# A change to a kernel

A Trainium2 kernel in raw Bass. Each change is traced through the code before it is run; then its result is given, and at the end why.

## The inputs

From the reference program:

~~~python
D_MODEL = 1024
BATCH = 1
SEQ = 512
DEPTH = 1
DEC_BATCH = 1
DEC_SEQ = 64
PAST_LEN = 512
CHUNK = 64
MIX_WIDTH = D_MODEL
R_WIDTH = MIX_WIDTH // 2
R_HEAD = 64
R_HEADS = R_WIDTH // R_HEAD
DECAY_LORA = 64
AAA_LORA = 64
GATE_LORA = 128
R_PROJ = 3 * R_WIDTH + DECAY_LORA + AAA_LORA + GATE_LORA
R_GN_EPS = R_HEAD * 1e-5
M_WIDTH = MIX_WIDTH - R_WIDTH
M_HEADDIM = 64
M_HEADS = M_WIDTH // M_HEADDIM
M_GROUPS = 2
M_STATE = 64
CONV_W = 4
CONV_DIM = M_WIDTH + 2 * M_GROUPS * M_STATE
M_PROJ = M_WIDTH + CONV_DIM + M_HEADS
IN_PROJ = R_PROJ + M_PROJ
N_KEYS = 128
N_EXPERTS = N_KEYS * N_KEYS
P_HEADS = 8
P_QDIM = 256
P_TOPK = 16
PEER_BLOCK = 256
NORM_EPS = 1e-6
kernel_name = 'hymba_rwkv7_mamba2_peer_stream_step'
~~~

The reference program's inputs, by name, type and shape:

~~~text
x_prompt: float32 [1, 512, 1024]
x_sample: float32 [1, 64, 1024]
state_rwkv_shift: float32 [1, 1, 1792]
state_rwkv_wkv: float32 [1, 1, 8, 64, 64]
state_mamba_conv: float32 [1, 1, 3, 768]
state_mamba_ssm: float32 [1, 1, 8, 64, 64]
norm1_w: float32 [1, 1024]
w_in: float32 [1, 1024, 3080]
rwkv_mu: float32 [1, 1792]
rwkv_w0: float32 [1, 512]
rwkv_w2: float32 [1, 64, 512]
rwkv_a0: float32 [1, 512]
rwkv_a2: float32 [1, 64, 512]
rwkv_g2: float32 [1, 128, 512]
rwkv_k_k: float32 [1, 512]
rwkv_k_a: float32 [1, 512]
rwkv_r_k: float32 [1, 8, 64]
rwkv_ln_w: float32 [1, 512]
rwkv_ln_b: float32 [1, 512]
mamba_conv_w: float32 [1, 4, 768]
mamba_conv_b: float32 [1, 768]
mamba_dt_bias: float32 [1, 8]
mamba_A_log: float32 [1, 8]
mamba_D: float32 [1, 8]
mamba_norm_w: float32 [1, 512]
w_out: float32 [1, 1024, 1024]
norm2_w: float32 [1, 1024]
peer_w_q: float32 [1, 1024, 2048]
peer_sub_keys: float32 [1, 2, 128, 128]
peer_u: float32 [1, 16384, 1024]
peer_v: float32 [1, 16384, 1024]
final_norm_w: float32 [1024]
~~~

## The kernel

This version passes the check below. Parts that the changes do not touch are left out, as marked.

~~~python
from contextlib import ExitStack
import numpy as np
import concourse.bass as bass
from concourse import mybir
F32 = mybir.dt.float32
F32R = mybir.dt.float32r
U32 = mybir.dt.uint32
ALU = mybir.AluOpType
ACT = mybir.ActivationFunctionType
AX_X = mybir.AxisListType.X
P = 128
D_MODEL = 1024
# ... lines 13 to 20 left out
HD = 64
R_PROJ = 1792
CONV_DIM = 768
CONV_W = 4
RT = R_PROJ // P
XT_ = CONV_DIM // P
# ... lines 27 to 30 left out
TOPK = 16
# ... lines 32 to 34 left out
DECAY_SCALE = -float(np.exp(-0.5))
LOWEST = -3.0e38
RWIN = SEQ + 1 + DEC_SEQ
XWIN = SEQ + CONV_W - 1 + DEC_SEQ
# ... lines 39 to 45 stand in the diff
G_STEPS = TOK // (2 * TB)
AHEAD5 = 2 * G_STEPS
AHEAD4 = 38
NH = NG - (AHEAD4 + AHEAD5) // JJ
# ... lines 50 to 57 stand in the diff
    s = np.arange(P)[:, None]
    t = np.arange(P)[None, :]
    c[:, C_ID:C_ID + P] = s == t
    c[:, C_ONE:C_ONE + P] = 1
    c[:, C_TRI:C_TRI + P] = s <= t
    c[:, C_REV:C_REV + P] = s > t
    mid = (s <= HD - 1)
# ... lines 65 to 76 stand in the diff
def bc(ap, axis, shape):
    return ap.unsqueeze(axis).broadcast_to(shape)
def three_products(pe, out, ah, al, bh, bl, first, last):
    pe.matmul(out, ah, bh, start=first, stop=False)
    pe.matmul(out, ah, bl, start=False, stop=False)
    return pe.matmul(out, al, bh, start=False, stop=last)
class Acts:
    def __init__(self, core, ctx, name, x=None):
        self.x = core.sb(name + "_x", [P, DT, TOK], ctx=ctx) if x is None else x
        self.hi = core.sb(name + "_hi", [P, DT, TOK], F32R, ctx=ctx)
        self.lo = core.sb(name + "_lo", [P, DT, TOK], F32R, ctx=ctx)
# ... lines 88 to 90 left out
        self.psum = ctx.enter_context(nc.psum_tensor("banks", [P, 8, 512], F32))
        self.ident = self.sb("ident", [P, P])
# ... lines 93 to 97 left out
    def sb(self, name, shape, dt=F32, ctx=None):
        return (ctx or self.ctx).enter_context(self.nc.sbuf_tensor(name, shape, dt))
# ... lines 100 to 107 left out
        self.eng = eng
# ... lines 109 to 113 left out
class Gemm:
    def __init__(self, core, ctx, name, acts, count, dram, banks=(0, 1, 2, 3)):
        self.acts = acts
        self.core, self.count, self.dram, self.banks = core, count, dram, banks
# ... lines 118 to 121 left out
        self.high = core.sem(name + "_high")
        self.low = core.sem(name + "_low")
        self.done = core.sem(name + "_done")
        self.taken = core.sem(name + "_taken")
    def load(self, sp, c):
        if c >= 3:
            sp.wait_ge(self.low, c - 2)
        sp.dma_start(self.raw[:, c % 3, :], self.dram[c]).then_inc(self.loaded[c % 3], 16)
    def split_high(self, act, c):
# ... lines 131 to 133 left out
        act.activation(self.wh[:, c % 2, :], self.raw[:, c % 3, :], ACT.Copy).then_inc(self.high, 1)
    def split_low(self, pool, c):
        pool.wait_ge(self.high, c + 1)
# ... lines 137 to 155 left out
    def __init__(self, core, ctx, name, acts, which, halves, bank, sq=None):
        self.acts = acts
        self.core, self.which, self.halves, self.b = core, which, halves, bank
# ... lines 159 to 163 left out
        self.squared, self.summed, self.meaned, self.rooted, self.scaled, self.high, self.low = core.norm_sems
        self.b8, self.b9 = which * DT, which * (DT + 1)
    def make_room(self):
        core, ctx, name = self.core, self.ctx, self.name
        self.mean = core.sb(name + "_mean", [P, TOK], ctx=ctx)
        self.root = core.sb(name + "_root", [P, TOK], ctx=ctx)
        self.inv = core.sb(name + "_inv", [P, TOK], ctx=ctx)
# ... lines 171 to 215 left out
        self.cst = core.sb("shape_constants", [P, C_N], ctx=ctx)
# ... lines 217 to 222 left out
        for dst, src in ((self.cst[:, :], a["consts"]), (self.rows[:, :, :], a["rows"]),
                         (self.heads_row[:, :], a["mamba_D"]), (self.w2[:, :], a["w2"]), (self.g2[:, :], a["g2"])):
            sp.dma_start(dst, src).then_inc(self.loaded, 16)
def project_in(core, following):
    nc, a = core.nc, core.a
    with ExitStack() as ctx:
# ... lines 229 to 239 left out
        cst = par[:, 3 * RT + XT_ * (CONV_W + 1):].rearrange("p (x k) -> p x k", k=CONV_W - 1)
# ... lines 241 to 248 left out
        zeroed = core.sem("pads_zeroed")
# ... lines 250 to 257 left out
        with nc.Block() as block:
            @block.sync
            def _(sp):
# ... lines 261 to 270 left out
                for c in range(NCT - 1):
# ... lines 272 to 275 left out
                    if c < RT:
                        sp.wait_ge(mixed, c + 1)
                        dst = a["pm"][:, c, :]
                    elif c < RT + XT_:
                        sp.wait_ge(silued, c - RT + 1)
                        dst = a["xbc"][:, c - RT, :]
                    else:
                        sp.wait_ge(gemm.taken, c + 1)
                        dst = a["z"][:, c - RT - XT_, :]
# ... lines 285 to 307 left out
            def _(act):
# ... lines 309 to 324 left out
                for c in range(NCT):
                    act.wait_ge(gemm.done, c + 1)
                    a0, a1 = gemm.out(c, 0), gemm.out(c, 1)
# ... lines 328 to 336 left out
                    elif c < RT + XT_:
# ... lines 338 to 345 left out
                        act.activation(row[:, g + SEQ + g:], a1[:, n1:], ACT.Copy).then_inc(gemm.taken, 1)
                        if x >= 1:
                            silu(x - 1)
                    elif c < RT + XT_ + ZT:
# ... lines 350 to 353 left out
                        act.activation(out[:, c % 3, HALF:TOK], a1, ACT.Silu).then_inc(gemm.taken, 1)
                    else:
                        act.activation(dts[:, 0, 0:HALF], a0[0:8, :], ACT.Identity, bias=dtp[:, 0:1]).then_inc(dtc, 1)
                        act.activation(dts[:, 0, HALF:], a1[0:8, :], ACT.Identity, bias=dtp[:, 0:1]).then_inc(gemm.taken, 1)
# ... lines 358 to 364 left out
            def _(dve):
# ... lines 366 to 369 left out
                dve.wait_ge(zeroed, 2)
                for c in range(RT):
# ... lines 372 to 377 left out
                    dve.scalar_tensor_tensor(out=out[:, c % 3, 0:RWIN], in0=tmp[:, 0, 0:RWIN], scalar=mu[:, c:c + 1],
                                             in1=row[:, 1:], op0=ALU.mult, op1=ALU.add).then_inc(mixed, 1)
                    dve.wait_ge(mixed, c + 1)
                for x in range(XT_):
# ... lines 382 to 392 left out
                    dve.scalar_tensor_tensor(out=tmp[:, 1, :], in0=row[:, 3:3 + XWIN], scalar=cw[:, x, 3:4],
                                             in1=tmp[:, 0, :], op0=ALU.mult, op1=ALU.add).then_inc(conved, 1)
# ... lines 395 to 398 left out
                link(dve.tensor_scalar(dts[:, 0, :], dts[:, 0, :], 0.0, None, ALU.max))
                link(dve.tensor_tensor(dto[:, 0, :], dts[:, 0, :], dts[:, 1, :], ALU.add))
# ... lines 401 to 419 stand in the diff
        one = {
            "A1": [("k", "act"), ("w", "dve"), ("a", "dve"), ("r", "act"), ("v", "act"), ("g", "act"),
                   ("mb", "act"), ("mx", "act"), ("mz", "act")],
# ... lines 423 to 438 stand in the diff
class Banks:
    def __init__(self, core, jobs):
        self.core = core
        self.done = core.sem("banks_done")
# ... lines 443 to 448 left out
    def start(self, pe, name, i):
        n = self.number[name, i]
        if n >= 8:
            pe.wait_ge(*self.order[n - 8])
        return self.core.bank(n)
    def finish(self, ins):
        ins.then_inc(self.done, 1)
    def get(self, eng, name, i):
        n = self.number[name, i]
        eng.wait_ge(self.done, n + 1)
        return self.core.bank(n)
    def took(self, ins, name, i):
        ins.then_inc(self.order[self.number[name, i]][0], 1)
    def wait_taken(self, eng, name, i):
        eng.wait_ge(*self.order[self.number[name, i]])
def mix(core, params, om):
    nc, a = core.nc, core.a
    with ExitStack() as ctx:
        def sb(name, *shape, dt=F32):
            return core.sb(name, list(shape), dt, ctx)
        cst, rows, heads_row, w2, g2 = params.cst, params.rows, params.heads_row, params.w2, params.g2
# ... lines 470 to 473 left out
        dec2 = sb("decay_cols", P, 2, 4, 2)
        kk, km = sb("kk", P, HEADS, HD), sb("k_mod", P, HEADS, HD)
# ... lines 476 to 484 stand in the diff
        os_ = sb("o_tok", P, HEADS, HD)
# ... lines 486 to 508 left out
        zeroed = core.sem("states_zeroed")
# ... lines 510 to 513 left out
        x_rdy, xt_rdy = core.sem("inv_first"), core.sem("invT_first")
# ... lines 515 to 556 left out
        def run_parts(parts):
            for part, i in tile_parts():
                if part in parts:
                    parts[part](i, *TILES[i])
# ... lines 561 to 570 left out
        with nc.Block() as block:
            @block.sync
            def _(sp):
                def load(i):
                    tok, T, rc, xc = TILES[i]
                    for dst, src in ((pm_in[:, i % 2, :, 0:T], a["pm"][:, :, rc:rc + T]),
# ... lines 577 to 579 left out
                        sp.dma_start(dst, src).then_inc(rows_in[i % 2], 16)
# ... lines 581 to 591 left out
                sp.dma_start(a["ssm_out"][:, 1], ht[:, 4, :, :]).then_inc(stored, 16)
                sp.wait_ge(stored, 64)
# ... lines 594 to 600 stand in the diff
                def turned(name, i, T, srcs):
                    o = b.start(pe, name, i)
                    for n, src in enumerate(srcs):
                        ins = pe.transpose(o[0:T, n * P:n * P + src.shape[0]], src,
                                           ident[0:src.shape[0], 0:src.shape[0]])
                    b.finish(ins)
                def four(name, i, T, lhs, rhs):
                    o = b.start(pe, name, i)
                    for q in range(4):
                        ins = pe.matmul(o[0:T, q * T:(q + 1) * T], lhs(q), rhs(q), start=True, stop=True)
                    b.finish(ins)
                def a1(i, tok, T, rc, xc):
# ... lines 613 to 630 left out
                def a2(i, tok, T, rc, xc):
# ... lines 632 to 648 left out
                    for g in range(2):
                        o = b.start(pe, f"cb{g}", i)
                        gs = slice(g * HD, (g + 1) * HD)
                        b.finish(pe.matmul(o[0:T, 0:T], xbi[gs, 4], xbi[gs, 5], start=True, stop=True))
                def a4(i, tok, T, rc, xc):
# ... lines 654 to 659 stand in the diff
                        pe.wait_ge(hats, 4 * i + n + 1)
                        o = b.start(pe, name, i)
                        for q in range(4):
# ... lines 663 to 686 stand in the diff
                                pe.wait_ge(x_rdy, 2 * i + e + 1)
# ... lines 688 to 701 stand in the diff
                            for g in range(2):
                                gs = slice(g * HD, (g + 1) * HD)
                                o = b.start(pe, f"yo{g}", i)
                                b.finish(pe.matmul(o[0:T, 0:4 * HD], xbi[gs, 5], ht[gs, frm[i], :, :],
                                                   start=True, stop=True))
                        if n == 2:
                            pe.wait_ge(l_rdy, 2 * (i + 1))
                            pe.wait_ge(xdt_rdy, 2 * (i + 1))
                            o = b.start(pe, "yd", i)
                            for h in range(HEADS):
                                ins = pe.matmul(o[0:T, h * HD:(h + 1) * HD], seg2[0:T, i % 2, h, 0:T],
                                                xdt2[0:T, i % 2, h, :], start=True, stop=True)
                            b.finish(ins)
                        if n == 3:
                            o = b.start(pe, "st", i)
                            for g in range(2):
                                gs = slice(g * HD, (g + 1) * HD)
                                ins = pe.matmul(o[gs, 0:4 * HD], mbt2[0:T, i % 2, gs], xw2[0:T, i % 2, 4 * g:4 * g + 4, :],
# ... lines 720 to 725 stand in the diff
                    pe.wait_ge(s0d_rdy, 2 * (i + 1))
                    cols = [slice(h * HD, (h + 1) * HD) for h in range(HEADS)]
                    def pair_state(o, lhs, q, first):
                        pe.matmul(o[0:T, q * P:(q + 1) * P], lhs[:, q, 0:T],
# ... lines 730 to 741 left out
                    for e in range(2):
                        b.wait_taken(pe, f"ak{e}", i)
# ... lines 744 to 754 left out
                    for q in range(4):
                        pair_state(o, rT, q, q == 0)
                    for h in range(HEADS):
                        pick(o, rk, vt, h, False, False)
                    so = b.start(pe, "s", i)
# ... lines 760 to 766 stand in the diff
                    b.wait_taken(pe, "u", i)
                    for e in range(2):
                        b.wait_taken(pe, f"rb{e}", i)
# ... lines 770 to 773 left out
                def outs(name, i, T, src):
                    flat = src[:, :, :].rearrange("p h d -> p (h d)")
                    o = b.start(pe, name, i)
                    for q in range(4):
                        ins = pe.transpose(o[:, q * T:(q + 1) * T], flat[0:T, q * P:(q + 1) * P], ident[0:T, 0:T])
                    b.finish(ins)
# ... lines 780 to 787 stand in the diff
                def take(name, i, dst, cols, func=ACT.Copy, **kw):
                    src = b.get(act, name, i)[0:dst.shape[0], 0:cols]
                    if len(dst.shape) == 3:
                        src = src.rearrange("p (h d) -> p h d", d=dst.shape[2])
                    b.took(act.activation(dst, src, func, **kw), name, i)
                def a1(i, tok, T, rc, xc):
# ... lines 794 to 809 left out
                def a2(i, tok, T, rc, xc):
# ... lines 811 to 822 left out
                def a4(i, tok, T, rc, xc):
                    for g in range(2):
                        b.wait_taken(act, f"cst{g}", i)
                        sg = seg2[0:T, i % 2, 4 * g:4 * g + 4, 0:T]
                        act.activation(sg, sg, ACT.Exp).then_inc(seg_exp, 1)
                def b1(i, tok, T, rc, xc):
                    b_fence(act, i)
# ... lines 830 to 842 stand in the diff
                    return run
                def b5(i, tok, T, rc, xc):
# ... lines 845 to 848 left out
                    take("u", i, us[0:T], 512)
                    take("o", i, os_[0:T], 512)
                def c2(i, tok, T, rc, xc):
                    act.wait_ge(gnorm_in, i + 1)
# ... lines 853 to 865 stand in the diff
                def row(n, T):
                    return rows[0:T, n, :].rearrange("p (h d) -> p h d", d=HD)
                def per_head(ap, T):
                    return bc(ap, 2, [T, HEADS, HD])
                def a1(i, tok, T, rc, xc):
# ... lines 871 to 873 left out
                    TT(t0[0:T], kk[0:T], kk[0:T], ALU.mult).then_inc(ksq, 1)
                def a2(i, tok, T, rc, xc):
                    b.wait_taken(pool, "mb", i)
                    pool.tensor_copy(dab[0:T, :, 0:T], bc(mbt2[0:T, i % 2, P + 8:P + 16], 2, [T, HEADS, T])).then_inc(dab_rdy, 1)
                    b.wait_taken(pool, "mx", i)
                    TT(xdt2[0:T, i % 2], mxt2[0:T, i % 2], per_head(mbt2[0:T, i % 2, P:P + 8], T), ALU.mult).then_inc(xdt_rdy, 1)
                def a3(i, tok, T, rc, xc):
# ... lines 881 to 883 left out
                    TT(t1[0:T], t1[0:T], row(4, T), ALU.mult).then_inc(bonus, 1)
                    pool.wait_ge(cse, 3 * (i + 1))
                    pool.wait_ge(xdt_rdy, 2 * i + 1)
                    TT(xw2[0:T, i % 2], xdt2[0:T, i % 2], per_head(ecs2[0:T, i % 2, 1, :], T), ALU.mult).then_inc(xdt_rdy, 1)
                def b1(i, tok, T, rc, xc):
# ... lines 889 to 896 stand in the diff
                        TT(x, x, bc(cst[0:T, C_TRI:C_TRI + T], 1, [T, 4, T]), ALU.mult).then_inc(rk_rdy, 1)
                def l1(i, tok, T, rc, xc):
                    TT(t2[0:T], mxt2[0:T, i % 2], per_head(heads_row[0:T, :], T), ALU.mult).then_inc(skip, 1)
                def y2(i, tok, T, rc, xc):
# ... lines 901 to 905 left out
                    TT(t2[0:T], ym[0:T], ym[0:T], ALU.mult).then_inc(ysq, 1)
                def l5(i, tok, T, rc, xc):
# ... lines 908 to 910 left out
                    TT(ym[0:T], ym[0:T], row(7, T), ALU.mult).then_inc(om_rdy, 1)
                def b5(i, tok, T, rc, xc):
                    if i:
                        pool.wait_ge(or_rdy, i)
                    pool.wait_ge(bonus_sum, i + 1)
                    TT(t4[0:T], vt2[0:T, i % 2], per_head(bonus2[0:T, i % 2, :], T), ALU.mult).then_inc(bonus_v, 1)
# ... lines 917 to 928 stand in the diff
                def h3(ap):
                    return ap.rearrange("p (h d) -> p h d", d=HD)
                def per_head(ap, T):
# ... lines 932 to 937 stand in the diff
                    a_fence(dve, i)
                    for n, name in enumerate(("w", "a")):
                        o = b.get(dve, name, i)[0:T, :]
                        b.took(TT(wa[0:T, n, :], o, rows[0:T, n, :], ALU.add), name, i)
                def a2(i, tok, T, rc, xc):
                    dve.wait_ge(ksq, i + 1)
                    dve.tensor_reduce(small[0:T, 0, :], t0[0:T], AX_X, ALU.add).then_inc(knorm_in, 1)
# ... lines 945 to 948 left out
                    STT(out=km[0:T], in0=t0[0:T], scalar=1.0, in1=kt[0:T], op0=ALU.add, op1=ALU.mult).then_inc(kmod, 1)
                    dve.wait_ge(kmod, i + 1)
                def a2b(i, tok, T, rc, xc):
# ... lines 952 to 957 left out
                def a3(i, tok, T, rc, xc):
# ... lines 959 to 964 left out
                    TT(h3(bh2[0:T, i % 2, :]), t0[0:T], eneg[0:T], ALU.mult).then_inc(hats, 1)
                    TT(h3(kh2[0:T, i % 2, :]), km[0:T], eneg[0:T], ALU.mult).then_inc(hats, 1)
                def a4(i, tok, T, rc, xc):
# ... lines 968 to 975 left out
                    dve.tensor_reduce(bonus2[0:T, i % 2, :], t1[0:T], AX_X, ALU.add).then_inc(bonus_sum, 1)
                def a5(i, tok, T, rc, xc):
                    b.wait_taken(dve, "dec", i)
                    b.wait_taken(dve, "r", i)
                    if i:
                        b.wait_taken(dve, "rT", i - 1)
                    STT(out=h3(ah[0:T, :]), in0=kk[0:T], scalar=-1.0, in1=eexc[0:T], op0=ALU.mult, op1=ALU.mult).then_inc(hats, 1)
                    TT(h3(rh[0:T, :]), rt[0:T], einc[0:T], ALU.mult).then_inc(hats, 1)
                    for g in range(2):
# ... lines 985 to 987 left out
                        TT(sg, sg, bc(cb[0:T, g, 0:T], 1, [T, 4, T]), ALU.mult).then_inc(l_rdy, 1)
                def b1(i, tok, T, rc, xc):
                    b_fence(dve, i)
                    for e in range(2):
# ... lines 992 to 1017 stand in the diff
                                                   t2[0:T].rearrange("p (g h) d -> p g (h d)", g=2), AX_X, ALU.add))
                            TS(msmall[0:T, 2, 0:2], msmall[0:T, 1, 0:2], 1.0 / 256, NORM_EPS, ALU.mult,
                               ALU.add).then_inc(mnorm_in, 1)
                        if n == 5:
                            dve.wait_ge(mnorm, i + 1)
                            dve.reciprocal(msmall[0:T, 1, 0:2], msmall[0:T, 3, 0:2]).then_inc(yinv, 1)
                    return run
                def y1(i, tok, T, rc, xc):
# ... lines 1026 to 1029 left out
                def y2(i, tok, T, rc, xc):
# ... lines 1031 to 1033 left out
                def y3(i, tok, T, rc, xc):
# ... lines 1035 to 1038 left out
                def b5(i, tok, T, rc, xc):
                    o = b.get(dve, "s", i)[:, 0:4 * HD]
                    dve.wait_ge(s0d_rdy, 2 * (i + 1))
                    for e in range(2):
                        es = slice(e * HD, (e + 1) * HD)
# ... lines 1044 to 1046 left out
                    TT(st[:, into[i]], t5[:], bc(dec2[:, i % 2, :, 1], 2, [P, 4, HD]), ALU.mult).then_inc(states, 1)
                def c1(i, tok, T, rc, xc):
# ... lines 1049 to 1055 left out
                    link(dve.tensor_reduce(small_b[0:T, 2, :], t1[0:T], AX_X, ALU.add))
                    TS(small_b[0:T, 4, :], small_b[0:T, 2, :], 1.0 / HD, GN_EPS, ALU.mult, ALU.add).then_inc(gnorm_in, 1)
                def c3(i, tok, T, rc, xc):
                    dve.wait_ge(gnorm, i + 1)
# ... lines 1060 to 1066 stand in the diff
    with ExitStack() as ctx:
        gemm = Gemm(core, ctx, "wout", acts, DT, a["w_out"])
        om = acts.x
        x_in = [core.sem(f"res_in{n}") for n in range(4)]
        high, low, added = core.sem("o_high"), core.sem("o_low"), core.sem("res_added")
        with nc.Block() as block:
            @block.sync
            def _(sp):
# ... lines 1075 to 1077 left out
                for n in range(4):
                    sp.wait_ge(low, 2 * n + 2)
# ... lines 1080 to 1096 left out
            def _(act):
                for dt in range(DT):
                    if dt == 2:
                        gemm.split_high(act, 0)
                    act.activation(acts.hi[:, dt, :], om[:, dt, :], ACT.Copy).then_inc(high, 1)
# ... lines 1102 to 1107 left out
            def _(dve):
                for dt in range(DT):
                    dve.wait_ge(high, dt + 1)
                    dve.tensor_tensor(acts.lo[:, dt, :], om[:, dt, :], acts.hi[:, dt, :].bitcast(F32),
                                      ALU.subtract).then_inc(low, 1)
# ... lines 1113 to 1128 left out
def route(core, norm, gemm, jobs, sel, numbers):
    nc, a = core.nc, core.a
    with ExitStack() as ctx:
        def sb(name, *shape, dt=F32):
            return core.sb(name, list(shape), dt, ctx)
# ... lines 1134 to 1143 left out
        sc = sb("scores", P, 2, NT, N_KEYS)
# ... lines 1145 to 1153 left out
        rk = sb("pick_rank", P, 2, NT, TOPK, dt=U32)
# ... lines 1155 to 1159 left out
        ranked, zeroed = core.sem("ranked"), core.sem("scores_zeroed")
# ... lines 1161 to 1163 left out
        with nc.Block() as block:
# ... lines 1165 to 1195 left out
            def _(pe):
                def scores(c):
                    pe.wait_ge(gemm.taken, job_of_q[c] + 1)
                    if c >= 2:
                        pe.wait_ge(s_taken, c - 1)
                    for n, (tok, T, _, _) in enumerate(TILES):
                        bank = core.bank(4 + 2 * (c % 2) + n // 4)
                        ins = pe.matmul(bank[0:T, (n % 4) * P:(n % 4 + 1) * P], qT[:, c % 2, tok:tok + T],
                                        keys[:, c % 2, :], start=True, stop=True)
                    ins.then_inc(s_done, 1)
# ... lines 1206 to 1258 left out
            def _(dve):
# ... lines 1260 to 1292 left out
                for h in range(P_HEADS):
# ... lines 1294 to 1300 left out
                    c4 = cand[:, :, :].rearrange("p n (a b) -> p n a b", a=TOPK)
# ... lines 1302 to 1321 left out
        self.hi = core.sb("u_high", [P, 2, DT * P], F32R, ctx=ctx)
        self.lo = core.sb("u_low", [P, 2, DT * P], F32R, ctx=ctx)
        self.loaded = [core.sem(f"u_in{n}") for n in range(2)]
        self.high, self.low = core.sem("u_high_done"), core.sem("u_low_done")
# ... lines 1326 to 1335 left out
def spread_gates(core, acts, u, sel, iota):
    nc, a = core.nc, core.a
    with ExitStack() as ctx:
# ... lines 1339 to 1366 left out
        with nc.Block() as block:
            @block.sync
            def _(sp):
# ... lines 1370 to 1374 left out
                def send_gates(it, b):
                    sp.wait_ge(staged, it * PER + (8 * (b + 1) + BANKS))
                    dst = a["gates"][:, :, bass.ds(it * (2 * TB) + b * TB, TB), :].rearrange("g p t j -> p g (t j)")
# ... lines 1378 to 1431 left out
            def _(act):
# ... lines 1433 to 1444 left out
                with act.Fori(0, steps) as it:
                    for g in range(LEAD):
                        gate(it, g)
                    for g in range(PER):
# ... lines 1449 to 1456 left out
                        if g in SPLIT:
# ... lines 1458 to 1460 left out
                            act.activation(uh[:, s], u.raw[:, s, 0], ACT.Copy).then_inc(u_high, 1)
# ... lines 1462 to 1493 left out
def experts(core, acts, u, following):
    nc, a = core.nc, core.a
    with ExitStack() as ctx:
        def sb(name, *shape, dt=F32):
            return core.sb(name, list(shape), dt, ctx)
# ... lines 1499 to 1518 left out
        def groups(whole, loaded, before=None, after=None, align=None):
            def run(eng):
                if before:
# ... lines 1522 to 1534 stand in the diff
                if after:
                    after(eng)
            return run
        def load_gates(sp, g, par):
            sp.dma_start(gates[:, par], a["gates"][bass.ds(g, 1)].rearrange("o p t j -> p (o t) j")).then_inc(g_in[par], 16)
        def load_v(sp, g, first):
            for q in range(4):
                if not first:
                    sp.wait_ge(v_low, (g - 1) * 4 + q + 1)
                sp.dma_start(v_raw[:, q], a["v"][bass.ds(g, 1), :, q].rearrange("o p n -> p (o n)")).then_inc(v_in[q], 16)
        def sp_whole(sp, g, par, first, last):
            for s in range(2):
                if not first:
                    sp.wait_ge(u.low, (g - 1) * JJ + 2 * s + 2)
# ... lines 1549 to 1565 left out
        def split_v_high(act, g, q):
            act.wait_ge(v_in[q], g * 16 + 16)
            act.wait_ge(out_done, g * OUTS + 4 * q + 4 + OUTS)
            act.activation(vh[:, q], v_raw[:, q], ACT.Copy).then_inc(v_high, 1)
# ... lines 1570 to 1572 left out
        def hidden(pe, g):
            for jj in range(JJ):
                n = g * JJ + jj
                pe.wait_ge(u.low, n + 1)
# ... lines 1577 to 1695 left out
def finish(core, norm):
    nc, a = core.nc, core.a
    stored = core.sem("y_stored")
    norm.make_room()
    with nc.Block() as block:
        @block.sync
        def _(sp):
            for dt in range(DT):
                sp.wait_ge(norm.scaled, norm.b9 + dt + 2)
                sp.dma_start(a["y"][:, dt, :], norm.y[:, dt, :]).then_inc(stored, 16)
            sp.wait_ge(stored, 16 * DT)
        @block.scalar
        def _(act):
            norm.act_root(act)
        @block.vector
        def _(dve):
            norm.dve(dve)
def build(nc, a):
    with ExitStack() as ctx:
        core = Core(nc, ctx, a)
# ... lines 1716 to 1802 left out
    return tuple(np.ascontiguousarray(o) for o in outs)
~~~

## The check

Each version is built for the chip and then run in the instruction-level simulator with its race detector on. The run must end, and the outputs must be finite and agree with the reference within bounds. A version can fail by a data race, a semaphore race, a deadlock, NaN or inf, wrong values, a read of memory that it has not written, or a refusal by the build. The simulator fills memory that was never written with NaN and refuses most reads of bytes that still belong to an earlier tile.

## Change 1, to the kernel above

~~~diff
--- before.py
+++ after.py
@@ -39,7 +39,8 @@
 TILES = [(0, P, 0, 0), (P, P, P, P), (2 * P, P, 2 * P, 2 * P), (3 * P, P, 3 * P, 3 * P),
          (SEQ, DEC_SEQ, SEQ + 1, SEQ + CONV_W - 1)]
 NT = len(TILES)
-LEVELS = 7
+LEVELS = 6
+HALF_T = 64
 JJ = 4
 NG = N_KEYS // JJ
 TB = 32
@@ -50,8 +51,9 @@
 KEY4, KEY5 = NH * JJ, NH * JJ + AHEAD4
 FETCH = 256
 C_ID, C_ONE, C_TRI, C_REV, C_DINC, C_DEXC = (P * n for n in range(6))
-C_MS, C_LT0, C_LEV = (P * n for n in range(6, 9))
-C_DCOL = C_LEV + P * LEVELS
+C_MS = P * 6
+C_MSB, C_IDB, C_LTB, C_LEV = (P * 7 + HALF_T * n for n in range(4))
+C_DCOL = C_LEV + HALF_T * LEVELS
 C_N = C_DCOL + 2
 def shape_constants():
     c = np.zeros((P, C_N), np.float32)
@@ -65,12 +67,16 @@
     c[:, C_DINC:C_DINC + P] = DECAY_SCALE * ((s <= t).astype(np.float32) - mid)
     c[:, C_DEXC:C_DEXC + P] = DECAY_SCALE * ((s < t).astype(np.float32) - mid)
     c[:, C_MS:C_MS + P] = s < t
+    s, t = s % HALF_T, np.arange(HALF_T)[None, :]
+    c[:, C_MSB:C_MSB + HALF_T] = s < t
+    c[:, C_IDB:C_IDB + HALF_T] = s == t
     for n in range(LEVELS):
         b = 1 << n
-        m = ((s // (2 * b) == t // (2 * b)) & (s // b > t // b)) | (s == t)
-        c[:, C_LEV + P * n:C_LEV + P * (n + 1)] = m if n else m & (s != t)
+        low = (s // (2 * b) == t // (2 * b)) & (s // b > t // b)
+        c[:, C_LEV + HALF_T * n:C_LEV + HALF_T * (n + 1)] = (low | (s == t)) if n else low
         if n == 0:
-            c[:, C_LT0:C_LT0 + P] = m.T
+            high = (s // 2 == t // 2) & (t > s)
+            c[:, C_LTB:C_LTB + HALF_T] = high | (s == t)
     c[:, C_DCOL] = DECAY_SCALE * mid[:, 0]
     c[:, C_DCOL + 1] = DECAY_SCALE * (~mid[:, 0])
     return c
@@ -401,19 +407,20 @@
                 dve.tensor_scalar(dto[:, 1, :], dto[:, 0, :], dtp[:, 2:3], -1.0, ALU.mult, ALU.mult).then_inc(dtv, 1)
 def tile_parts():
     parts = [(name, 0) for name in ("A1", "A2", "A2b", "A3", "A4", "A5")]
-    between = {1: ("C1", "Y1", "A1"), 2: ("C2", "A2", "Y2", "A2b"), 3: ("C3", "A3", "Y3"), 4: ("A4", "C4"), 5: ("A5",)}
+    between = {1: ("C1", "Y1", "S1", "A1"), 2: ("C2", "A2", "Y2", "A2b", "S2"), 3: ("C3", "A3", "Y3", "S3"),
+               4: ("A4", "C4"), 5: ("A5",)}
     for i in range(NT):
         parts.append(("B1", i))
         for n in range(1, last_level(i) + 1):
             parts.append((f"L{n}", i))
             for name in between.get(n, ()):
-                j = i + {"A": 1, "Y": 0, "C": -1}[name[0]]
+                j = i + {"A": 1, "Y": 0, "S": 0, "C": -1}[name[0]]
                 if 0 <= j < NT:
                     parts.append((name, j))
         parts.append(("B5", i))
     return parts + [(f"C{n}", NT - 1) for n in range(1, 5)]
 def last_level(i):
-    return LEVELS - 1 if TILES[i][1] == P else LEVELS - 2
+    return LEVELS if TILES[i][1] == P else LEVELS - 1
 def mixer_jobs():
     jobs = []
     for part, i in tile_parts():
@@ -423,16 +430,18 @@
             "A2": [("cinc", "act"), ("cexc", "act"), ("dec", "act"), ("cs", "dve"), ("cb0", "dve"), ("cb1", "dve")],
             "A4": [("cst0", "dve"), ("cst1", "dve")],
             "B1": [("bT", "act"), ("kT", "act"), ("aT", "act"), ("rT", "act")]
-                  + [(f"{name}{e}", "dve") for name in ("ab", "m", "ak", "rb") for e in range(2)]
-                  + [("rk0", "act"), ("rk1", "act")],
+                  + [(f"{name}{e}", "dve") for name in ("ab", "m") for e in range(2)]
+                  + [(f"al{e}", "act") for e in range(2) if TILES[i][1] == P],
+            "S1": [("ak0", "dve"), ("ak1", "dve")],
+            "S2": [("rb0", "dve"), ("rb1", "dve")],
+            "S3": [("rk0", "act"), ("rk1", "act")],
             "B5": [("y", "act"), ("om", "act"), ("u", "act"), ("o", "act"), ("s", "dve")],
             "C4": [("or", "act")],
         }.get(part, [])
         if part[0] == "L":
             n = int(part[1])
-            one = [(f"q{n}{e}", "dve") for e in range(2)]
-            for e in range(2):
-                one += [(f"x{n}{e}", "act")] * (n < last_level(i)) + [(f"t{n}{e}", "act")]
+            one = [(f"q{n}{e}", "dve" if n < LEVELS else "act") for e in range(2)]
+            one += [(f"x{n}{e}", "act") for e in range(2)]
             one += {1: [("yo0", "dve"), ("yo1", "dve")], 2: [("yd", "dve")], 3: [("st", "dve")]}.get(n, [])
         jobs += [(name, i, taker) for name, taker in one]
     return jobs
@@ -476,9 +485,11 @@
         bh2, kh2 = (sb(n, P, 2, R_WIDTH) for n in ("b_hat", "k_hat"))
         ah, rh = (sb(n, P, R_WIDTH) for n in ("a_hat", "r_hat"))
         bT, kT, aT, rT = (sb(n, P, 4, P) for n in ("b_hatT", "k_hatT", "a_hatT", "r_hatT"))
-        mT, ak, rb, rk = (sb(n, P, 2, 4, P) for n in ("mT", "akT", "rbT", "rkT"))
-        xx, xt = sb("inv", P, 2, 4, P), sb("invT", P, 2, 4, P)
-        pq = sb("level", P, 2, 4, P)
+        ak, rb, rk = (sb(n, P, 2, 4, P) for n in ("akT", "rbT", "rkT"))
+        mT, mL = sb("mT_blocks", P, 2, 4, HALF_T), sb("mT_corner", HALF_T, 2, 4, HALF_T)
+        inv = sb("inv_blocks", P, 2, 2, 4, HALF_T)
+        xt = sb("invT", P, 2, 4, P)
+        pq = sb("level", P, 2, 4, HALF_T)
         s0d = sb("s_mid_pairs", P, 4, 2, HD)
         st = sb("wkv_states", P, 5, 4, HD)
         us = sb("u_sol", P, HEADS, HD)
@@ -594,7 +605,7 @@
             @block.tensor
             def _(pe):
                 pe.wait_ge(par_in, 7 * 16)
-                pe.wait_ge(zeroed, 3)
+                pe.wait_ge(zeroed, 4)
                 ident = core.ident
                 def rows_of(i, T):
                     return (x[:, i % 2, :, 0:T] for x in (pm_in, xbc_in, z_in, dt_in))
@@ -654,6 +665,33 @@
                     pe.wait_ge(dab_rdy, i + 1)
                     for g in range(2):
                         four(f"cst{g}", i, T, lambda h: dab[0:T, 4 * g + h, 0:T], lambda h: cst[0:T, C_TRI:C_TRI + T])
+                def scores(name, i, T, lhs, rhs):
+                    o = [b.start(pe, f"{name}{e}", i) for e in range(2)]
+                    for q in range(4):
+                        for e in range(2):
+                            es = slice(e * HD, (e + 1) * HD)
+                            ins = pe.matmul(o[e][0:T, q * T:(q + 1) * T], lhs[es, q, 0:T], rhs[es, q, 0:T],
+                                            start=True, stop=True)
+                            if q == 3:
+                                b.finish(ins)
+                def blocks(name, i, T, lhs, rhs):
+                    o = [b.start(pe, f"{name}{e}", i) for e in range(2)]
+                    for q in range(4):
+                        for e in range(2):
+                            es = slice(e * HD, (e + 1) * HD)
+                            for d in range(T // HALF_T):
+                                ds = slice(d * HALF_T, (d + 1) * HALF_T)
+                                ins = pe.matmul(o[e][ds, q * HALF_T:(q + 1) * HALF_T], lhs[es, q, ds], rhs[es, q, ds],
+                                                start=True, stop=True)
+                            if q == 3:
+                                b.finish(ins)
+                def by_block(o, T, lhs, rhs, at=0):
+                    for q in range(4):
+                        for d in range(T // HALF_T):
+                            ds = slice(d * HALF_T, (d + 1) * HALF_T)
+                            ins = pe.matmul(o[ds, at + q * HALF_T:at + (q + 1) * HALF_T], lhs[ds, q, :], rhs[ds, q, :],
+                                            start=True, stop=True)
+                    return ins
                 def b1(i, tok, T, rc, xc):
                     b_fence(pe, i)
                     for n, (name, src) in enumerate((("bT", bh2[:, i % 2]), ("kT", kh2[:, i % 2]), ("aT", ah), ("rT", rh))):
@@ -663,24 +701,27 @@
                             ins = pe.transpose(o[:, q * T:(q + 1) * T], src[0:T, q * P:(q + 1) * P], ident[0:T, 0:T])
                         b.finish(ins)
                     b.wait_taken(pe, "aT", i)
-                    def scores(name, lhs, rhs):
-                        o = [b.start(pe, f"{name}{e}", i) for e in range(2)]
+                    blocks("ab", i, T, bT, aT)
+                    blocks("m", i, T, aT, bT)
+                    if T == P:
+                        lo, hi = slice(0, HALF_T), slice(HALF_T, P)
+                        o = [b.start(pe, f"al{e}", i) for e in range(2)]
                         for q in range(4):
                             for e in range(2):
                                 es = slice(e * HD, (e + 1) * HD)
-                                ins = pe.matmul(o[e][0:T, q * T:(q + 1) * T], lhs[es, q, 0:T], rhs[es, q, 0:T],
+                                ins = pe.matmul(o[e][lo, q * HALF_T:(q + 1) * HALF_T], bT[es, q, lo], aT[es, q, hi],
                                                 start=True, stop=True)
                                 if q == 3:
                                     b.finish(ins)
-                    scores("ab", bT, aT)
-                    scores("m", aT, bT)
+                def s1(i, tok, T, rc, xc):
+                    scores("ak", i, T, kT, aT)
+                def s2(i, tok, T, rc, xc):
                     b.wait_taken(pe, "rT", i)
-                    scores("ak", kT, aT)
-                    scores("rb", bT, rT)
-                    scores("rk", kT, rT)
+                    scores("rb", i, T, bT, rT)
+                def s3(i, tok, T, rc, xc):
+                    scores("rk", i, T, kT, rT)
                 def level(n):
                     def run(i, tok, T, rc, xc):
-                        last = last_level(i)
                         xbi = xbc_in[:, i % 2, :, 0:T]
                         for e in range(2):
                             if n == 1:
@@ -688,14 +729,12 @@
                                 pe.wait_ge(xt_rdy, 2 * i + e + 1)
                             else:
                                 b.wait_taken(pe, f"x{n - 1}{e}", i)
-                            four(f"q{n}{e}", i, T, lambda q: mT[0:T, e, q, 0:T], lambda q: xx[0:T, e, q, 0:T])
+                            b.finish(by_block(b.start(pe, f"q{n}{e}", i), T, mT[:, e], inv[:, e, 0]))
                         for e in range(2):
                             b.wait_taken(pe, f"q{n}{e}", i)
-                            if n > 1:
-                                b.wait_taken(pe, f"t{n - 1}{e}", i)
-                            if n < last:
-                                four(f"x{n}{e}", i, T, lambda q: xt[0:T, e, q, 0:T], lambda q: pq[0:T, e, q, 0:T])
-                            four(f"t{n}{e}", i, T, lambda q: pq[0:T, e, q, 0:T], lambda q: xt[0:T, e, q, 0:T])
+                            o = b.start(pe, f"x{n}{e}", i)
+                            by_block(o, T, inv[:, e, 1], pq[:, e])
+                            b.finish(by_block(o, T, pq[:, e], inv[:, e, 1], 4 * HALF_T))
                         if n == 1:
                             if i not in (0, 4):
                                 b.wait_taken(pe, "st", i - 1)
@@ -720,6 +759,20 @@
                                                 start=True, stop=True)
                             b.finish(ins)
                     return run
+                def join(i, tok, T, rc, xc):
+                    lo, hi = slice(0, HALF_T), slice(HALF_T, P)
+                    def four_blocks(name, e, out, lhs, rhs):
+                        o = b.start(pe, f"{name}{e}", i)
+                        for q in range(4):
+                            ins = pe.matmul(o[out, q * HALF_T:(q + 1) * HALF_T], lhs(q), rhs(q), start=True, stop=True)
+                        b.finish(ins)
+                    for e in range(2):
+                        b.wait_taken(pe, f"al{e}", i)
+                        b.wait_taken(pe, f"x{LEVELS - 1}{e}", i)
+                        four_blocks(f"q{LEVELS}", e, hi, lambda q: mL[:, e, q, :], lambda q: inv[lo, e, 0, q, :])
+                    for e in range(2):
+                        b.wait_taken(pe, f"q{LEVELS}{e}", i)
+                        four_blocks(f"x{LEVELS}", e, lo, lambda q: pq[hi, e, q, :], lambda q: xt[hi, e, q, hi])
                 def b5(i, tok, T, rc, xc):
                     vt, bh, kh = vt2[:, i % 2], bh2[:, i % 2], kh2[:, i % 2]
                     last = last_level(i)
@@ -760,7 +813,7 @@
                     to_state(so, kh, vt, True)
                     b.wait_taken(pe, "y", i)
                     for e in range(2):
-                        b.wait_taken(pe, f"t{last}{e}", i)
+                        b.wait_taken(pe, f"x{last}{e}", i)
                     for h in range(HEADS):
                         ins = pick(u, xt, ys, h, True, True)
                     b.finish(ins)
@@ -780,8 +833,8 @@
                 def c4(i, tok, T, rc, xc):
                     pe.wait_ge(or_rdy, i + 1)
                     outs("or", i, T, os_)
-                run_parts({"A1": a1, "A2": a2, "A4": a4, "B1": b1, "B5": b5, "C4": c4,
-                           **{f"L{n}": level(n) for n in range(1, LEVELS)}})
+                run_parts({"A1": a1, "A2": a2, "A4": a4, "B1": b1, "S1": s1, "S2": s2, "S3": s3, "B5": b5, "C4": c4,
+                           **{f"L{n}": level(n) for n in range(1, LEVELS)}, f"L{LEVELS}": join})
             @block.scalar
             def _(act):
                 act.wait_ge(par_in, 7 * 16)
@@ -830,13 +883,32 @@
                     for name, dst in (("bT", bT), ("kT", kT), ("aT", aT), ("rT", rT)):
                         take(name, i, dst[:, :, 0:T], 4 * T)
                     for e in range(2):
+                        if T == P:
+                            take(f"al{e}", i, mL[:, e], 4 * HALF_T)
+                def s3(i, tok, T, rc, xc):
+                    for e in range(2):
                         take(f"rk{e}", i, rk[0:T, e, :, 0:T], 4 * T)
+                def last_blocks(name, i, e, T):
+                    o = b.get(act, name, i)[:, :].rearrange("p (x q t) -> p x q t", x=2, t=HALF_T)
+                    if T == P:
+                        act.activation(inv[0:HALF_T, e, 0], o[0:HALF_T, 0], ACT.Copy)
+                    for d in range(T // HALF_T):
+                        ds = slice(d * HALF_T, (d + 1) * HALF_T)
+                        ins = act.activation(xt[ds, e, :, ds], o[ds, 1], ACT.Copy)
+                    b.took(ins, name, i)
+                def join(i, tok, T, rc, xc):
+                    lo, hi = slice(0, HALF_T), slice(HALF_T, P)
+                    for name, out, dst in ((f"q{LEVELS}", hi, pq[hi]), (f"x{LEVELS}", lo, xt[lo, :, :, hi])):
+                        for e in range(2):
+                            o = b.get(act, f"{name}{e}", i)[out, 0:4 * HALF_T].rearrange("p (q t) -> p q t", t=HALF_T)
+                            b.took(act.activation(dst[:, e], o, ACT.Copy), f"{name}{e}", i)
                 def level(n):
                     def run(i, tok, T, rc, xc):
                         for e in range(2):
-                            if n < last_level(i):
-                                take(f"x{n}{e}", i, xx[0:T, e, :, 0:T], 4 * T)
-                            take(f"t{n}{e}", i, xt[0:T, e, :, 0:T], 4 * T)
+                            if n < LEVELS - 1:
+                                take(f"x{n}{e}", i, inv[0:T, e].rearrange("p x q t -> p (x q t)"), 8 * HALF_T)
+                            else:
+                                last_blocks(f"x{n}{e}", i, e, T)
                         if n == 4:
                             act.wait_ge(mnorm_in, i + 1)
                             act.activation(msmall[0:T, 3, 0:2], msmall[0:T, 2, 0:2], ACT.Sqrt).then_inc(mnorm, 1)
@@ -853,13 +925,14 @@
                     act.activation(small_b[0:T, 5, :], small_b[0:T, 4, :], ACT.Sqrt).then_inc(gnorm, 1)
                 def c4(i, tok, T, rc, xc):
                     take("or", i, om[:, 0:4, tok:tok + T], 4 * T)
-                run_parts({"A1": a1, "A2": a2, "A4": a4, "B1": b1, "B5": b5, "C2": c2, "C4": c4,
-                           **{f"L{n}": level(n) for n in range(1, LEVELS)}})
+                run_parts({"A1": a1, "A2": a2, "A4": a4, "B1": b1, "S3": s3, "B5": b5, "C2": c2, "C4": c4,
+                           **{f"L{n}": level(n) for n in range(1, LEVELS)}, f"L{LEVELS}": join})
             @block.gpsimd
             def _(pool):
                 pool.memset(st[:, 0, :, :], 0.0).then_inc(zeroed, 1)
                 pool.memset(ht[:, 0, :, :], 0.0).then_inc(zeroed, 1)
                 pool.memset(s0d[:], 0.0).then_inc(zeroed, 1)
+                pool.memset(xt[:], 0.0).then_inc(zeroed, 1)
                 pool.wait_ge(par_in, 7 * 16)
                 link = core.chains["pool"].on(pool)
                 TT = pool.tensor_tensor
@@ -889,8 +962,9 @@
                     b_fence(pool, i)
                     for e in range(2):
                         b.wait_taken(pool, f"m{e}", i)
-                        x = xx[0:T, e, :, 0:T]
-                        TT(x, x, bc(core.ident[0:T, 0:T], 1, [T, 4, T]), ALU.add).then_inc(x_rdy, 1)
+                        x = inv[0:T, e, 0]
+                        TT(x, x, bc(cst[0:T, C_IDB:C_IDB + HALF_T], 1, [T, 4, HALF_T]), ALU.add).then_inc(x_rdy, 1)
+                def s3(i, tok, T, rc, xc):
                     for e in range(2):
                         b.wait_taken(pool, f"rk{e}", i)
                         x = rk[0:T, e, :, 0:T]
@@ -917,12 +991,12 @@
                 def c3(i, tok, T, rc, xc):
                     if i < NT - 1:
                         scale_outputs(pool, link, i, T)
-                run_parts({"A1": a1, "A2": a2, "A3": a3, "B1": b1, "L1": l1, "Y2": y2, "L5": l5, "B5": b5, "C3": c3})
+                run_parts({"A1": a1, "A2": a2, "A3": a3, "B1": b1, "S3": s3, "L1": l1, "Y2": y2, "L5": l5, "B5": b5, "C3": c3})
             @block.vector
             def _(dve):
                 link = core.chains["dve"].on(dve)
                 dve.wait_ge(par_in, 7 * 16)
-                dve.wait_ge(zeroed, 3)
+                dve.wait_ge(zeroed, 4)
                 TT, STT, TS = dve.tensor_tensor, dve.scalar_tensor_tensor, dve.tensor_scalar
                 def row(n, T):
                     return rows[0:T, n, :].rearrange("p (h d) -> p h d", d=HD)
@@ -932,6 +1006,11 @@
                     return bc(ap, 2, [T, HEADS, HD])
                 def mask4(c, T):
                     return bc(cst[0:T, c:c + T], 1, [T, 4, T])
+                def block_mask(c, T):
+                    return bc(cst[0:T, c:c + HALF_T], 1, [T, 4, HALF_T])
+                def in_blocks(name, i, T, dst, mask):
+                    o = b.get(dve, name, i)[0:T, 0:4 * HALF_T].rearrange("p (q t) -> p q t", t=HALF_T)
+                    b.took(TT(dst, o, block_mask(mask, T), ALU.mult), name, i)
                 def q4(o, T):
                     return o[0:T, 0:4 * T].rearrange("p (q t) -> p q t", t=T)
                 def a1(i, tok, T, rc, xc):
@@ -992,26 +1071,26 @@
                         es = slice(e * HD, (e + 1) * HD)
                         TT(s0d[es, :, e, :], st[es, frm[i]], bc(dec2[es, i % 2, :, 0], 2, [HD, 4, HD]),
                            ALU.mult).then_inc(s0d_rdy, 1)
-                    def masked(name, e, dst, mask):
+                    for e in range(2):
+                        in_blocks(f"ab{e}", i, T, mT[0:T, e], C_MSB)
+                    for e in range(2):
+                        in_blocks(f"m{e}", i, T, inv[0:T, e, 0], C_LEV)
+                    b.wait_taken(dve, "ab1", i)
+                    for e in range(2):
+                        link(TT(mT[0:T, e], mT[0:T, e], block_mask(C_IDB, T), ALU.add))
+                        TT(inv[0:T, e, 1], mT[0:T, e], block_mask(C_LTB, T), ALU.mult).then_inc(xt_rdy, 1)
+                def masked(name, i, T, dst, mask):
+                    for e in range(2):
                         o = q4(b.get(dve, f"{name}{e}", i), T)
                         b.took(TT(dst[0:T, e, :, 0:T], o, mask4(mask, T), ALU.mult), f"{name}{e}", i)
-                    one = bc(core.ident[0:T, 0:T], 1, [T, 4, T])
-                    for e in range(2):
-                        masked("ab", e, mT, C_MS)
-                    for e in range(2):
-                        masked("m", e, xx, C_LEV)
-                    b.wait_taken(dve, "ab1", i)
-                    for e in range(2):
-                        link(TT(mT[0:T, e, :, 0:T], mT[0:T, e, :, 0:T], one, ALU.add))
-                        TT(xt[0:T, e, :, 0:T], mT[0:T, e, :, 0:T], mask4(C_LT0, T), ALU.mult).then_inc(xt_rdy, 1)
-                    for name, dst, mask in (("ak", ak, C_MS), ("rb", rb, C_TRI)):
-                        for e in range(2):
-                            masked(name, e, dst, mask)
+                def s1(i, tok, T, rc, xc):
+                    masked("ak", i, T, ak, C_MS)
+                def s2(i, tok, T, rc, xc):
+                    masked("rb", i, T, rb, C_TRI)
                 def level(n):
                     def run(i, tok, T, rc, xc):
                         for e in range(2):
-                            o = q4(b.get(dve, f"q{n}{e}", i), T)
-                            b.took(TT(pq[0:T, e, :, 0:T], o, mask4(C_LEV + n * P, T), ALU.mult), f"q{n}{e}", i)
+                            in_blocks(f"q{n}{e}", i, T, pq[0:T, e], C_LEV + n * HALF_T)
                         if n == 4:
                             dve.wait_ge(ysq, i + 1)
                             link(dve.tensor_reduce(msmall[0:T, 1, 0:2],
@@ -1060,7 +1139,7 @@
                     dve.reciprocal(small_b[0:T, 6, :], small_b[0:T, 5, :]).then_inc(ginv, 1)
                     if i == NT - 1:
                         scale_outputs(dve, link, i, T)
-                run_parts({"A1": a1, "A2": a2, "A2b": a2b, "A3": a3, "A4": a4, "A5": a5, "Y1": y1, "Y2": y2, "Y3": y3, "B1": b1, "B5": b5, "C1": c1, "C3": c3,
+                run_parts({"A1": a1, "A2": a2, "A2b": a2b, "A3": a3, "A4": a4, "A5": a5, "Y1": y1, "Y2": y2, "Y3": y3, "B1": b1, "S1": s1, "S2": s2, "B5": b5, "C1": c1, "C3": c3,
                            **{f"L{n}": level(n) for n in range(1, LEVELS)}})
 def project_out(core, acts, norm, following):
     nc, a = core.nc, core.a
@@ -1522,13 +1601,11 @@
                     before(eng)
                 whole(eng, 0, 0, first=True, last=False)
                 if align:
-                    eng.addr_align(align)
+                    eng.addr_align(align, max_nops=0)
                 with eng.Fori(0, NH // 2 - 1) as it:
                     whole(eng, it * 2 + 1, 1, first=False, last=False)
                     whole(eng, it * 2 + 2, 0, first=False, last=False)
                 whole(eng, NH - 1, 1, first=False, last=True)
-                if align:
-                    eng.addr_align(align)
                 with eng.Fori(0, (NG - NH) // 2) as it:
                     loaded(eng, it * 2 + NH, 0)
                     loaded(eng, it * 2 + (NH + 1), 1)
~~~

### Trace

1. Hunks in order.
   - Constants: `LEVELS` 7→6, `HALF_T = 64`, block masks `C_MSB, C_IDB, C_LTB, C_LEV`, and `C_LT0` removed.
   - `tile_parts` adds S1, S2, S3. `last_level` becomes 6 or 5. `mixer_jobs` adds `al`, moves `ak/rb/rk`, and merges `t` into `x`.
   - SBUF: `mT` halved, new `mL` and `inv`, `xx` removed, `pq` halved, `xt` kept.
   - PE: `zeroed` 4, helpers `scores/blocks/by_block`, new `b1`, `s1..s3`, `level`, `join`, and the `u` wait.
   - ACT: `al`, `s3`, `last_blocks`, `join`. Pool: memset of `xt`, `s3`. DVE: `in_blocks`, `s1`, `s2`, with no L6.
   - `experts`: `addr_align(align, max_nops=0)`, and one alignment removed.

2. Constants. The four names are 896, 960, 1024 and 1088; `C_DCOL = 1088 + 6*64 = 1472` and `C_N = 1474`. The highest level read is n=5, columns 1408 to 1471, which is inside. `mid` is computed before `s, t = s % HALF_T, ...`, and `C_MS` is also filled before the rebinding, so `C_DCOL` keeps its 128-row meaning. At n=5, b=32, the mask joins the 32-blocks of one 64-block.

3. Do bank numbers match the PE's start order? For a full tile, counting from B1: bT, kT, aT, rT 0–3; ab 4–5; m 6–7; al 8–9; q1 10–11; x1 12–13; yo 14–15; ak 16–17 (S1 precedes A1); then A1. The PE runs `blocks("ab")`, `blocks("m")`, `al`, both q, both x, yo, then `s1`. This matches. For L6 the jobs are q60, q61, x60, x61, and `join` starts both q, then both x. For T=64 `al` is absent in the list, in the PE and in ACT alike.

4. Taker order must match the list as well.
   - ACT takes bT, kT, aT, rT, al0, al1, later x per level, rk in S3 after x3, and in L6 q60, q61, x60, x61.
   - DVE takes ab0, ab1, m0, m1, q1. The names yo and ak follow as Y1 then S1, while the list has yo in L1 before ak in S1.
   - S2 stands after A2, Y2 and A2b. The lines that take cs, cb and yd are left out, but the next DVE jobs used to be q3 in L3, which still follow these parts.

5. Could reuse eight banks later deadlock? q10 (10) waits for aT (2), x10 (12) for ab0, yo0 (14) for m0, ak0 (16) for al0. Each is taken in B1. Around yd: cinc to cb1 are +1 to +6, rb0 +7, and rb1 +8 waits for yd. If yd is taken in Y2 (those lines are left out), DVE does that before its S2. Around st: cst1 is +8, and Y3 lies before A4. In L6, q61 waits only for earlier banks and x60 for q60 taken, which ACT does first. No cycle appears.

6. Level arithmetic. `by_block(..., mT[:, e], inv[:, e, 0])` gives M·X per 64-block. The x bank receives `inv[:, e, 1]`ᵀ·pq = X·pq in columns 0–255 and pqᵀ·Xᵀ in 256–511. `inv[0:T, e].rearrange("p x q t -> p (x q t)")` has 512 columns in exactly that order. The start values are `inv[...,0]` = level-0 part plus identity (Pool) and `inv[...,1] = mT * C_LTB` after the identity is added. This is the old recurrence restricted to the blocks.

7. The corner. `al` gives out[j in lo, t in hi] = b_j·a_t, so `mL` is A21ᵀ on partitions 0–63. q6 puts A21·X1 on partitions 64–127. x6 with `pq[hi]` and `xt[hi, e, q, hi]` = X2ᵀ gives (X2·A21·X1)ᵀ on partitions 0–63, and ACT copies it to `xt[lo, :, :, hi]`. That is the transposed lower-left block of the inverse. No mask is needed, since every t in hi exceeds every j in lo.

8. Is all of `xt` defined when `u` reads it? Diagonal blocks come from `last_blocks`, upper right from `join`, lower left from `pool.memset(xt[:], 0.0)`. No later line writes the lower left. The memset is the fourth increment, the PE waits `zeroed, 4`, and ACT's first `xt` write follows x5 from that PE, so the order is transitive. `u` waits for `x{last}`, which is x6 or x5.

9. Reuse hazards.
   - `pq[hi]` is written by ACT after q6, which the PE issued after x5, so x5's reads of pq are done. Next-tile DVE writes to pq follow its q1 done count, after x6.
   - `inv[0:64, e, 0]` is overwritten at level 5 after x5 done, and both products of that e precede `finish`. `join` waits `x5e` before reading it.
   - `mL` is rewritten after the next `al`, later in PE order than q6. The next tile's `xt` writes follow x5 of that tile, after `u`.
   - Moved `ak`, `rb`, `rk` still land before B5, where `wait_taken` on `ak{e}` and `rb{e}` stands. Any PE wait on `rk_rdy` is among the left-out lines. Their count stays two per tile.

10. `last_blocks` puts the increment on the last of up to three ACT copies. Does it cover the earlier ones? The Trainium skill gives ScalarE a strict FIFO queue and engine-attached updates on completion. It states in-order completion outright only for matmuls, so this rests on the FIFO account. The copies write disjoint bytes, and the first two are identical in kind to the last. A small doubt remains.

11. Do row tiles collide in PSUM? `by_block` issues d=0 at row 0, output partitions 0–63, and d=1 at row 64, output partitions 64–127, in the same bank. The Trainium skill on PSUM quotes AWS that different row tiles may not access the same bank at once, yet its measured collision is for one bank × quadrant. Here the quadrants differ. In `blocks`, `al` and `scores` the e halves, which are different row tiles, go to separate banks. Each matmul has start=True and no partial sum is carried, so clearing bits costs nothing. This closes on the quadrant measurement, with residual risk.

12. Legality and space. Operands start at partition 0 or 64, with lhs and rhs on equal rows. The new DVE and Pool inputs start at 0, and Pool touches only SBUF. ACT copies keep partitions equal (`pq[hi]` from bank hi). `mL` as [64,4,64] takes 256 columns. Space shrinks: `xx` to `inv` is equal, `mT` plus `mL` equals the old `mT`, `pq` and the constants are smaller.

13. `addr_align(align, max_nops=0)` concerns instruction placement only. The builder's handling of that argument is not visible, so a refusal cannot be shown from these lines. Dropping the second alignment removes no wait.

14. Nothing found leads to a failure. The riskiest new access is the PE's read of whole `xt` for `u`, closed by the memset, `pe.wait_ge(zeroed, 4)` and `b.wait_taken(pe, f"x{last}{e}", i)`. Next are the row tiles sharing a bank (step 11) and the builder argument. The forecast is a pass.

Verdict before the run: it passes the check (chance of passing: 80 in 100).

### Result

The version passed the check. It also gave the right result on a Trainium2 chip.

## Why change 1 passed

A near version failed with a data race:

~~~text
PsumBankConflict: PSUM bank conflict (core 0): PE WRITE(banks) and the earlier DVE READ(banks) both use PSUM bank 7, partitions 0-31, and nothing orders them: the earlier instruction is DVE instruction #143 and engine PE is only synchronized with DVE instructions through #141.
Prior Instruction I-5742 : DVE TensorTensor wait:S[banks_done]>=32 out=[dt.float32@y_mamba_set:[[512, 128], [1, 256]]] in=[dt.float32@banks_set+3584:[[4096, 128], [1, 256]], dt.float32@cs_exp_set:[[32, 128], [1, 4], [0, 64]]] op=AluOpType.mult  update:S[banks_taken_dve]++1
[cut]
~~~

From that version to this one:

~~~diff
--- before.py
+++ after.py
@@ -408,5 +408,5 @@
 def tile_parts():
     parts = [(name, 0) for name in ("A1", "A2", "A2b", "A3", "A4", "A5")]
-    between = {1: ("S1", "C1", "Y1", "A1"), 2: ("S2", "C2", "A2", "Y2", "A2b"), 3: ("S3", "C3", "A3", "Y3"),
+    between = {1: ("C1", "Y1", "S1", "A1"), 2: ("C2", "A2", "Y2", "A2b", "S2"), 3: ("C3", "A3", "Y3", "S3"),
                4: ("A4", "C4"), 5: ("A5",)}
     for i in range(NT):
~~~

The easiest place to break is the order in which DVE releases banks. `took` increments one counter per taker, and `start` waits for a value tied to the job list. The printed uses imply that values follow list order; the lines that build `order` are left out. The list has `yo0`, `yo1` (L1) before `ak0`, `ak1` (S1), so DVE must run Y1 before S1. `1: ("C1", "Y1", "S1", "A1")` ensures that.

The near version has `("S1", "C1", "Y1", "A1")`. In tile 0 the list gives `yo0` number 31, which is bank 7 and the `banks_done` >=32 of the message. It is DVE's 14th listed take. With S1 first, the 14th actual take is `ak0`. PE may then start number 39, likely `v` of the next tile, in bank 7 while `yo0` is still unread. The message fits: PE is synchronized through DVE #141 and the reader is #143, likely `ak0`, `ak1`, `yo0` in turn.

The rule comes from the code; the message confirms the conflict. The kernel before the change took `ak` and `rb` inside B1, ahead of L1, in list order. The near version on a chip: not run. The Trainium skill on PSUM says such an overlap of TensorE and VectorE raises `PSUM_COLLISION`.

The trace in hindsight. Step 4 decided it: "Taker order must match the list as well", with "Y1 then S1" set against `yo` before `ak`. It did not say that one shared counter would let an `ak0` take pass for `yo0`, and step 14 ranked `xt` as riskiest instead.

Step 12 is false: "`mL` as [64,4,64] takes 256 columns". The declaration `HALF_T, 2, 4, HALF_T` gives 2*4*64 = 512 columns, which its own sum needs.

For S2, steps 4 and 5 rested on left-out lines for `yd` and `cs`. Steps 10 and 11 left doubts on ScalarE completion and row tiles sharing a bank; the correct chip run shows no harm in that run. Step 13's doubt about `max_nops=0` is settled: the build accepts it.

To carry over. When a job that shares a per-engine release counter moves to another part of a static schedule, compare each taker's actual release order with the job list that assigns the wait values, and find which bank a swapped release would free early.
